# A change to a kernel

A Trainium2 kernel in raw Bass. Each change is traced through the code before it is run; then its result is given, and at the end why.

## The inputs

From the reference program:

~~~python
D_MODEL = 1024
BATCH = 1
SEQ = 512
DEPTH = 1
PLE_DIM = 256
MIX_WIDTH = D_MODEL
ATTN_WIDTH = MIX_WIDTH // 2
SGU_WIDTH = MIX_WIDTH - ATTN_WIDTH
HEAD_DIM = 64
N_ATTN_HEADS = ATTN_WIDTH // HEAD_DIM
N_SGU_GROUPS = 4
SGU_GROUP_DIM = SGU_WIDTH // N_SGU_GROUPS
SGU_CHUNK = 128
DILATION_PAIRS = ((128, 1), (512, 4), (2048, 16))
QBLK = 128
D_FF = ((8 * D_MODEL + 3 * 256 - 1) // (3 * 256)) * 256
PROJ_COLS = 3 * ATTN_WIDTH + 2 * SGU_WIDTH
EPS = 1e-6
NEG = -1e30
DEPTH_2 = 2
N_MIXERS = 2
N_A_LAYERS = (DEPTH_2 + 1) // 2
N_B_LAYERS = DEPTH_2 // 2
Q_BLOCK = 128
SB_HEADS = 16
SB_HEAD_DIM = D_MODEL // SB_HEADS
DSA_HEADS = 16
DSA_LATENT = 128
DSA_V_DIM = D_MODEL // DSA_HEADS
IDX_HEADS = 8
IDX_DIM = 64
TOPK_MAX = 256
DSA_IN = DSA_HEADS * DSA_LATENT + DSA_LATENT + IDX_HEADS * IDX_DIM + IDX_DIM + IDX_HEADS
NUM_BUCKETS = 32
MAX_DISTANCE = 128
FFN_DIM = 2816
CONV_W = 3
RMS_EPS = 1e-6
NEG_2 = -1e30
_drawn_inputs = setup_inputs
def setup_inputs(seed=0):
    out = dict(first_inputs(seed))
    for name, value in second_inputs(seed + 1).items():
        if name != "x":
            out[name + "_2"] = value
    return out
def setup_inputs(seed=0):
    import zlib
    import numpy as np
    out = dict(_drawn_inputs(seed))
    spreads = {}
    factors = {'sgu_ln_g': 3.478,
     'sgu_ln_b': 6.822,
     'b_pe_gate': 8.0,
     'ada_b_2': 6.372,
     'norm_mix_2': 6.356,
     'norm_ffn_2': 4.896,
     'dsa_q_norm_2': 8.0,
     'dsa_k_norm_2': 8.0,
     'rel_bias_2': 5.067,
     'ffn_conv_b_2': 8.0}
    for name, (base, spread) in spreads.items():
        noise = np.random.default_rng([zlib.crc32(name.encode()), seed]).standard_normal(out[name].shape)
        drawn = base * np.exp(spread * noise) if base else spread * noise
        out[name] = __import__('jax').numpy.asarray(drawn.astype(out[name].dtype))
    for name, factor in factors.items():
        out[name] = (out[name] * factor).astype(out[name].dtype)
    return out
~~~

## The kernel

This version passes the check below. Parts that the changes do not touch are left out, as marked.

~~~python
from contextlib import ExitStack
import math
import numpy as np
import concourse.bass as bass
from concourse import mybir
F32 = mybir.dt.float32
F32R = mybir.dt.float32r
BF16 = mybir.dt.bfloat16
U32 = mybir.dt.uint32
ACT = mybir.ActivationFunctionType
ALU = mybir.AluOpType
P = 128
S = 512
D = 1024
DC = D // P
TT = S // P
ATT = 512
A_HEADS, A_HD = 8, 64
GROUPS = 4
# ... lines 20 to 22 left out
B_HEADS, B_HD = 16, 64
D_HEADS, D_LAT, D_V = 16, 128, 64
IDX_HEADS, IDX_DIM = 8, 64
TOPK = 128
# ... lines 27 to 31 left out
RAW = 4
SPLIT = 2
MOD = 6 * DC
# ... lines 35 to 40 left out
START, _n = {}, 0
for _name, _count in PHASES:
    START[_name] = _n
    _n += _count
N_BLOCKS = _n
# ... lines 46 to 57 left out
SPLIT_AT, _n = {}, 0
for _name, _count in SPLITS:
    SPLIT_AT[_name] = _n
# ... lines 61 to 63 left out
X_AT = {"post_mix": 0, "post_ffn": 8, "pe_gate": 16, "out2": 24, "down2": 32, "out3": 40, "down3": 48}
# ... lines 65 to 74 left out
def two_blocks(nc, x_in, p_in, vecs_in, stream_in, ada_in, consts_in, bias_in, onehot_in, rel_in, wi_in,
               sgu_g_in, sgu_b_in, bs_in, ws_in, c_in, scratch, out):
    ctx = ExitStack()
    def sb(name, shape, dt=F32, stack=None):
        return (stack or ctx).enter_context(nc.sbuf_tensor(name, shape, dt))
    def sem(name):
        return ctx.enter_context(nc.semaphore(name))
    with ctx:
        x = sb("x", [P, DC, S])
        a_hi = sb("a_hi", [P, DC, S], F32R)
        a_lo = sb("a_lo", [P, DC, S], F32R)
        raw = sb("raw", [P, RAW, BLOCK])
        w_hi = sb("w_hi", [P, SPLIT, BLOCK], F32R)
        w_lo = sb("w_lo", [P, SPLIT, BLOCK], F32R)
        big = sb("big", [P, 24, S])
        tmp = sb("tmp", [P, 4, S])
# ... lines 91 to 95 left out
        rstd = sb("rstd", [P, S])
        vecs = sb("vecs", [P, N_VECS])
# ... lines 98 to 103 stand in the diff
        ada_part = sb("ada_part", [P, ADA_STEP])
        n_stat = 2 * D_HEADS * TT
# ... lines 106 to 111 left out
        wi_raw = sb("wi_raw", [P, DC * IDX_HEADS])
        wi_hi = sb("wi_hi", [P, DC, IDX_HEADS], F32R)
# ... lines 114 to 121 left out
        with ExitStack() as second:
            probs_t = sb("probs_t", [P, 4, S], F32, second)
# ... lines 124 to 132 left out
        bank = [ctx.enter_context(nc.psum_tensor(f"bank{i}", [P, S], F32)) for i in range(8)]
# ... lines 134 to 136 left out
        neg_ones = consts[:, 2, :]
        neg_suffix = consts[:, 3, :]
# ... lines 139 to 143 left out
        def mod(layer, which, c):
            return mods[:, layer * MOD + which * DC + c:layer * MOD + which * DC + c + 1]
# ... lines 146 to 151 stand in the diff
        block_done = sem("block_done")
        banks_free = {"act": sem("banks_free_act"), "dve": sem("banks_free_dve")}
        down_done = sem("down_done")
        down_taken = sem("down_taken")
        vecs_landed, consts_landed, x_landed, bias_landed = sem("vecs_landed"), sem("consts_landed"), sem("x_landed"), sem("bias_landed")
        rows_landed, cond_landed, p_landed, wi_landed = sem("rows_landed"), sem("cond_landed"), sem("p_landed"), sem("wi_landed")
        onehot_landed = sem("onehot_landed")
        masks_ready = sem("masks_ready")
        sq_ready, sq_added, sum_ready = sem("sq_ready"), sem("sq_added"), sem("sum_ready")
        var_ready, rstd_ready = sem("var_ready"), sem("rstd_ready")
        scaled_ready, hi_ready, lo_ready = sem("scaled_ready"), sem("hi_ready"), sem("lo_ready")
        x_ready = sem("x_ready")
        z_step, z_std, z_normed = sem("z_step"), sem("z_std"), sem("z_normed")
        ws_masked = sem("ws_masked")
        mixed_ready, mixed_step, sgu_ready = sem("mixed_ready"), sem("mixed_step"), sem("sgu_ready")
        post_step = sem("post_step")
        silu_ready, conv_base, conv_step, hidden_ready = sem("silu_ready"), sem("conv_base"), sem("conv_step"), sem("hidden_ready")
        cond_ready, ada_done, ada_copied, mods_ready = sem("cond_ready"), sem("ada_done"), sem("ada_copied"), sem("mods_ready")
        ada_landed = [sem(f"ada_landed{j}") for j in range(4)]
        pe_ready, gate_ready, gate_step = sem("pe_ready"), sem("gate_ready"), sem("gate_step")
        index_init = sem("index_init")
        rel_row, rel_copied, rel_stored, tables_landed = sem("rel_row"), sem("rel_copied"), sem("rel_stored"), sem("tables_landed")
        out_stored = sem("out_stored")
        wi_split, wi_ready, wi_taken = sem("wi_split"), sem("wi_ready"), sem("wi_taken")
        relu_ready, index_ready, index_added = sem("relu_ready"), sem("index_ready"), sem("index_added")
# ... lines 177 to 266 left out
        def pe_attention(pe, sems, units, queries, keys, values, probs, mask, evacuated):
            n = len(units)
            for step in range(n + 3):
                if step < n:
                    h, i = units[step]
                    cols = P * (i + 1)
# ... lines 273 to 278 left out
                    m.then_inc(sems["scores"], 1)
# ... lines 280 to 298 left out
        def dve_attention(v, sems, units, tables, base, low=None):
            for step in range(len(units) + 5):
                if low is not None and step >= 5 and units[step - 5][0] % 2 and units[step - 5][1] == TT - 1:
                    low(v, units[step - 5][0] // 2)
                if step < len(units):
                    u = step
                    h, i = units[u]
                    cols = P * (i + 1)
                    v.wait_ge(sems["scores"], u + 1)
# ... lines 308 to 311 left out
                if 1 <= step <= len(units):
                    u = step - 1
                    h, i = units[u]
                    cols = P * (i + 1)
                    v.wait_ge(sems["exp"], u + 1)
# ... lines 317 to 320 left out
        def act_attention(a, sems, units, probs, base, evacuate):
            for step in range(len(units) + 3):
                if step < len(units):
                    u = step
                    h, i = units[u]
                    cols = P * (i + 1)
                    a.wait_ge(sems["masked"], u + 1)
                    a.activation(tmp[:, u % 4, 0:cols], tmp[:, u % 4, 0:cols], ACT.Exp, bias=neg_max[:, base + u:base + u + 1],
                                 scale=-1.0, accum_out=den[:, base + u:base + u + 1]).then_inc(sems["exp"], 1)
                if 1 <= step <= len(units):
                    u = step - 1
                    h, i = units[u]
                    cols = P * (i + 1)
# ... lines 334 to 336 left out
                    a.activation(probs(u)[:, 0:cols], bank[(3, 5)[u % 2]][:, 0:cols], ACT.Copy).then_inc(sems["copied"], 1)
                if step >= 3:
                    u = step - 3
                    h, i = units[u]
# ... lines 341 to 442 stand in the diff
                k = k0 + c
                if waits is not None:
# ... lines 445 to 469 left out
        def dve_scale_split(v, name, split, chunks, srcs, gain, shift=None, first=0):
# ... lines 471 to 499 left out
        def dve_split_hidden(v, name):
            for t in range(FC):
                v.wait_ge(hi_ready, SPLIT_AT[name] + t + 1)
                v.tensor_tensor(a_lo[:, t % 4, :], big[:, t, :], f32(a_hi[:, t % 4, :]), ALU.subtract).then_inc(lo_ready, 1)
        def wait_down(e, n, c):
            if c < DC - 1:
                e.wait_ge(down_done, (DC - 1) * n + c + 1)
            else:
                e.wait_ge(block_done, START[("down1", "down2", "down3")[n]] + FC)
        block = ctx.enter_context(nc.Block())
        @block.sync
        def _(sp):
# ... lines 512 to 515 left out
            def load(j, b):
                sp.wait_ge(split_ready, b - (RAW - 1))
                sp.dma_start(raw[:, j, :], stream_in[bass.ds(b, 1)].rearrange("o p n -> (o p) n")).then_inc(raw_landed[j], 16)
            with sp.Fori(1, N_BLOCKS // RAW) as r:
                for j in range(RAW):
                    load(j, r * RAW + j)
            for b in range(N_BLOCKS // RAW * RAW, N_BLOCKS):
                load(b % RAW, b)
            for c in range(DC):
                sp.wait_ge(x_ready, X_AT["down3"] + c + 1)
                sp.dma_start(out[:, c, :], x[:, c, :]).then_inc(out_stored, 16)
# ... lines 527 to 534 stand in the diff
                pool.sem_inc(split_begun, 1)
# ... lines 536 to 551 stand in the diff
                m = pe.matmul(bank[5 + n][0:D_HEADS, 0:SPAN // 2], big_flat[0:BUCKETS, 20 * S + SPAN:20 * S + SPAN + D_HEADS],
                              big_flat[0:BUCKETS, 20 * S + n * (SPAN // 2):20 * S + (n + 1) * (SPAN // 2)], start=True, stop=True)
# ... lines 554 to 558 left out
            pe.wait_ge(z_normed, 2 * 16 + TT)
            pe.wait_ge(ws_masked, 1)
            for g in range(GROUPS):
                if g == 3:
                    pe.wait_ge(mixed_step, 1)
                for i in range(TT):
                    m = pe.matmul(bank[5 + g % 3][:, i * P:(i + 1) * P], big[:, 16 + i, g * P:(g + 1) * P], ws[:, g, :],
                                  start=True, stop=True)
                m.then_inc(mixed_ready, 1)
            pe_tiles(pe, "k")
            pe_token_tiles(pe, "v")
# ... lines 570 to 578 stand in the diff
            pe_tiles(pe, "out1", SPLIT_AT["sgu"])
            pe_sum(pe, 24, 3)
            pe_sum(pe, 32, 4)
            pe_tiles(pe, "gu1", SPLIT_AT["pre_ffn"])
# ... lines 583 to 586 left out
            pe.wait_ge(lo_ready, SPLIT_AT["p"] + 2)
            for b in range(2):
                s = (START["pe_proj"] + b) % SPLIT
                pe.wait_ge(split_ready, START["pe_proj"] + b + 1)
                for t in range(4):
                    pe.wait_ge(*freed("pe_proj", 4 * b + t - 3))
                    for k in range(2):
                        o = (2 * t + k) * P
                        m = pe_three_passes(pe, bank[t][:], w_hi[:, s, o:o + P], w_lo[:, s, o:o + P],
                                            a_hi[:, 4 + k, :], a_lo[:, 4 + k, :], k == 0, k == 1)
                    if t < 3:
                        m.then_inc(pe_ready, 1)
                m.then_inc(block_done, 1)
            pe_tiles(pe, "pe_gate", SPLIT_AT["pe_gate"])
            pe_sum(pe, 48, 6)
            pe_tiles(pe, "bq", SPLIT_AT["mix0"])
# ... lines 603 to 608 stand in the diff
            pe_tiles(pe, "gu2", SPLIT_AT["ffn0"])
            pe_down(pe, "down2", 1)
            pe_sum(pe, 64, 8)
            pe_tiles(pe, "qi", SPLIT_AT["mix1"])
            pe_tiles(pe, "ki")
            pe.wait_ge(wi_split, 2)
            for t in range(TT):
                for k in range(DC):
                    m = pe_three_passes(pe, bank[7][:, t * 8:(t + 1) * 8], a_hi[:, k, t * P:(t + 1) * P],
                                        a_lo[:, k, t * P:(t + 1) * P], wi_hi[:, k, :], wi_lo[:, k, :], k == 0, k == DC - 1)
            m.then_inc(wi_ready, 1)
            def index_scores(n):
                i, h = 1 + n // IDX_HEADS, n % IDX_HEADS
# ... lines 622 to 633 stand in the diff
                    pe.wait_ge(qvar_ready, 2 * m - 1)
                pe.matmul(sum_bank[:], ones, tmp[:, m % 2, :], start=True, stop=True).then_inc(qsum_ready, 1)
            pe_begin(pe, "lat")
            pe_tile(pe, "lat", 0, 0)
            for i in range(D_HEADS):
                pe_tile(pe, "dq", i % 4, i, first_bank=1)
                head_sum(i)
                for n in range(4 * i, min(4 * i + 4, 3 * IDX_HEADS)):
                    index_scores(n)
            head_sum(D_HEADS)
# ... lines 644 to 646 left out
            pe.wait_ge(split_ready, START["uv"] + 1)
# ... lines 648 to 654 left out
            m.then_inc(block_done, 1)
            pe.wait_ge(*freed("uv", 8))
            pe.wait_ge(selected, 4)
            pe_attention(pe, d_sems, d_units,
                         lambda h, i: big[:, h, i * P:(i + 1) * P],
                         lambda h, cols: k_lat[:, 0:cols],
                         lambda h, j: big[:, 16 + 2 * j + h // 8, 64 * (h % 8):64 * (h % 8) + 64],
                         lambda u: probs_t[:, u % 4, :],
                         lambda i, cols: not_selected[:, i, 0:cols],
                         lambda c: (lo_ready, SPLIT_AT["dattn"] + c + 1))
            pe_tiles(pe, "out3", SPLIT_AT["dattn"])
            pe_sum(pe, 72, 9)
            pe_tiles(pe, "gu3", SPLIT_AT["ffn1"])
            pe_down(pe, "down3", 2)
# ... lines 669 to 674 stand in the diff
            phase = "gu2" if layer == 0 else "gu3"
            a.preload_act_table(ACT.Silu)
            with a.Fori(0, FC // 2) as r:
                for jj in range(2):
                    a.wait_ge(hidden_ready, layer * FC + jj + 1 + 2 * r)
                    for g in range(2):
                        n = 2 * jj + g
                        col = VEC["conv"] + (layer * FC + jj) * 8 + 4 * g
                        a.wait_ge(block_done, START[phase] + n + 1 + 4 * r)
                        a.activation(tmp[:, n, :], bank[n][:], ACT.Identity, bias=vecs[:, bass.ds(r * 16 + (col + 3), 1)],
                                     scale=vecs[:, bass.ds(r * 16 + (col + 2), 1)]).then_inc(conv_base, 1)
                    counter, value = freed(phase, 2 * jj + 1)
                    a.wait_ge(counter, value + 4 * r)
                    a.activation(tmp[:, 2 * jj, :], tmp[:, 2 * jj, :], ACT.Silu).then_inc(silu_ready, 1)
# ... lines 689 to 700 left out
        def _(a):
# ... lines 702 to 712 left out
            a.sem_inc(banks_free["act"], 4)
            a.sem_inc(banks_free["dve"], 4)
# ... lines 715 to 719 left out
            for n in range(2):
                a.activation(y_flat[0:D_HEADS, n * (SPAN // 2):(n + 1) * (SPAN // 2)], bank[5 + n][0:D_HEADS, 0:SPAN // 2],
                             ACT.Copy).then_inc(rel_copied, 1)
            a.wait_ge(rel_copied, 2)
            a.dma_start(scratch, y_flat[0:D_HEADS, 0:SPAN]).then_inc(rel_stored, 16)
            for t in range(TT):
                act_tile(a, "z", t, START["z"] + 3, big[:, 16 + t, :], ACT.Gelu_apprx_tanh)
            for c in range(4):
                act_tile(a, "u", c, START["u"] + c, big[:, 12 + c, :], ACT.Gelu_apprx_tanh)
# ... lines 729 to 731 left out
            for n in range(4):
                ada_load(a, n, n)
# ... lines 734 to 745 stand in the diff
            act_rstd(a, 1)
            act_high(a, "sgu", 4, first=4)
            def a_evacuate(a, c):
                a.activation(big[:, c, :], bank[6 + c % 2][:], ACT.Copy).then_inc(a_sems["evac"], 1)
            act_attention(a, a_sems, a_units, lambda u: y[:, u % 4, :], 0, a_evacuate)
            act_squares(a, "attn", [big[:, c, :] for c in range(4)], lambda c: (a_sems["evac"], c + 1))
            act_rstd(a, 2)
            act_high(a, "attn", 4)
            act_stream_squares(a, "post_mix", 4, lambda c: a.wait_ge(block_done, START["out1"] + c + 1), banks_free["act"])
# ... lines 755 to 759 left out
            with a.Fori(0, FC // 2) as r:
                for jj in range(2):
# ... lines 762 to 764 left out
                    a.wait_ge(block_done, START["gu1"] + 2 * jj + 1 + 4 * r)
                    a.activation(tmp[:, 2 * jj, :], bank[2 * jj][:], ACT.Silu).then_inc(silu_ready, 1)
            act_split_hidden(a, "down1")
            a.wait_ge(p_landed, 16)
            for k in range(2):
                a.activation(a_hi[:, 4 + k, :], big[:, 22 + k, :], ACT.Copy).then_inc(hi_ready, 1)
# ... lines 771 to 773 left out
            for c in range(DC):
                if c % 4 < 3:
                    a.wait_ge(pe_ready, 3 * (c // 4) + c % 4 + 1)
                else:
                    a.wait_ge(block_done, START["pe_proj"] + c // 4 + 1)
                a.activation(big[:, c, :], bank[c % 4][:], ACT.Copy).then_inc(banks_free["act"], 1)
            for c in range(DC):
                a.wait_ge(x_ready, X_AT["post_ffn"] + c + 1)
                a.activation(a_hi[:, c, :], x[:, c, :], ACT.Copy).then_inc(hi_ready, 1)
            for c in range(DC):
                if c >= 4:
                    a.wait_ge(x_ready, X_AT["pe_gate"] + c - 3)
                act_tile(a, "pe_gate", c, START["pe_gate"] + c, tmp[:, c % 4, :], ACT.Sigmoid, bias=vec("b_pe_gate", c))
            act_x_squares(a, "mix0", "pe_gate")
            act_rstd(a, 6)
# ... lines 789 to 801 stand in the diff
                a.dma_start(dst[:], src).then_inc(tables_landed, 16)
            act_x_squares(a, "ffn0", "out2")
# ... lines 804 to 807 left out
            act_x_squares(a, "mix1", "down2")
            act_rstd(a, 8)
# ... lines 810 to 816 stand in the diff
            def head_square(m):
                b = START["lat"] if m == 0 else START["dq"] + m - 1
                a.wait_ge(block_done, b + 1)
                if m >= 2:
                    a.wait_ge(qsum_ready, m - 1)
                a.activation(tmp[:, m % 2, :], bank[m % 4][:], ACT.Square).then_inc(qsq_ready, 1)
# ... lines 823 to 827 left out
            def index_relu(n):
                cols = P * (2 + n // IDX_HEADS)
                a.wait_ge(index_ready, n + 1)
                if n >= 4:
                    a.wait_ge(index_added, n - 3)
                a.activation(probs_t[:, n % 4, 0:cols], bank[5 + n % 3][:, 0:cols], ACT.Relu).then_inc(relu_ready, 1)
            head_square(0)
            a.activation(lat_hi[:], bank[0][:], ACT.Copy).then_inc(lat_split, 1)
# ... lines 836 to 872 left out
        def dve_conv(v, layer):
            phase = "gu2" if layer == 0 else "gu3"
            with v.Fori(0, FC // 2) as r:
                for jj in range(2):
                    for g in range(2):
# ... lines 878 to 880 left out
                        v.scalar_tensor_tensor(tmp[:, n, 1:S], bank[n][:, 0:S - 1], vecs[:, bass.ds(r * 16 + (col + 1), 1)],
                                               tmp[:, n, 1:S], ALU.mult, ALU.add).then_inc(conv_step, 1)
                        v.wait_ge(conv_step, layer * 2 * FC + n + 1 + 4 * r)
                        v.scalar_tensor_tensor(tmp[:, n, 2:S], bank[n][:, 0:S - 2], vecs[:, bass.ds(r * 16 + col, 1)],
                                               tmp[:, n, 2:S], ALU.mult, ALU.add).then_inc(banks_free["dve"], 1)
# ... lines 886 to 888 left out
                    v.tensor_tensor(big[:, bass.ds(r * 2 + jj, 1), :].rearrange("p o s -> p (o s)"), tmp[:, 2 * jj, :],
                                    tmp[:, 2 * jj + 1, :], ALU.mult).then_inc(hidden_ready, 1)
        def dve_residual(v, update, layer, which, ready, n):
            for c in range(DC):
                ready(c)
                v.scalar_tensor_tensor(x[:, c, :], bank[c % n][:], mod(layer, which, c), x[:, c, :], ALU.mult,
                                       ALU.add).then_inc(x_ready, 1)
        @block.vector
        def _(v):
# ... lines 898 to 903 stand in the diff
            v.wait_ge(rows_landed, 64)
            v.tensor_tensor(ws[:], ws[:], upper.unsqueeze(1).broadcast_to([P, GROUPS, P]), ALU.mult).then_inc(ws_masked, 1)
            for t in range(TT):
                v.wait_ge(*freed("z", t + 1))
                for g in range(GROUPS):
# ... lines 909 to 917 left out
            for n in range(16):
                t, g = n // 4, n % 4
                zg = big[:, 16 + t, g * P:(g + 1) * P]
                v.tensor_scalar(zg, zg, z_mv[:, n, 0:1], z_rstd[:, n:n + 1], ALU.subtract, ALU.mult).then_inc(z_normed, 1)
            for t in range(TT):
                zt = big[:, 16 + t, :].rearrange("p (g i) -> p g i", g=GROUPS)
                v.wait_ge(z_normed, 16 + 4 * t + 4)
                v.tensor_tensor(zt, zt, sgu_g[:].unsqueeze(1).broadcast_to([P, GROUPS, P]), ALU.mult).then_inc(z_step, 1)
# ... lines 926 to 974 left out
            for n in range(4):
                layer, which = n // 2, (1, 4)[n % 2]
                name = ("norm_mix_2", "norm_ffn_2")[n % 2]
                at = layer * MOD + which * DC
# ... lines 979 to 981 left out
            for k in range(2):
                v.wait_ge(hi_ready, SPLIT_AT["p"] + k + 1)
                v.tensor_tensor(a_lo[:, 4 + k, :], big[:, 22 + k, :], f32(a_hi[:, 4 + k, :]), ALU.subtract).then_inc(lo_ready, 1)
            dve_norm_x(v, "post_ffn")
            dve_post_norm(v, "post_ffn", 1)
            for c in range(DC):
                v.wait_ge(hi_ready, SPLIT_AT["pe_gate"] + c + 1)
                v.tensor_tensor(a_lo[:, c, :], x[:, c, :], f32(a_hi[:, c, :]), ALU.subtract).then_inc(lo_ready, 1)
            for c in range(DC):
                v.wait_ge(*freed("pe_gate", c + 1))
                v.tensor_tensor(tmp[:, c % 4, :], tmp[:, c % 4, :], big[:, c, :], ALU.mult).then_inc(gate_step, 1)
                v.wait_ge(gate_step, c + 1)
                v.tensor_tensor(x[:, c, :], x[:, c, :], tmp[:, c % 4, :], ALU.add).then_inc(x_ready, 1)
            dve_norm_x(v, "mix0")
# ... lines 996 to 1001 stand in the diff
            dve_conv(v, 0)
            dve_split_hidden(v, "down2")
# ... lines 1004 to 1006 left out
            v.wait_ge(wi_landed, 16)
            v.tensor_copy(wi_hi[:].rearrange("p k h -> p (k h)"), wi_raw[:]).then_inc(wi_split, 1)
# ... lines 1009 to 1014 stand in the diff
            v.tensor_copy(not_selected[:, 0, 0:P], causal).then_inc(selected, 1)
            v.tensor_scalar(kq_gain[:], vec("dsa_k_norm_2", 0), vec("dsa_q_norm_2", 0), D_LAT ** -0.5, ALU.mult, ALU.mult).then_inc(lat_split, 1)
            def index_add(n):
                i, h = 1 + n // IDX_HEADS, n % IDX_HEADS
                cols = P * (i + 1)
# ... lines 1020 to 1026 stand in the diff
                                       ALU.mult, ALU.add).then_inc(index_added, 1)
            def top_round(n):
# ... lines 1029 to 1037 stand in the diff
                v.match_replace(scores, top8[:], scores, TAKEN).then_inc(top_step, 1)
# ... lines 1039 to 1046 stand in the diff
                    v.wait_ge(qrstd_ready, m)
                v.tensor_scalar(var[:], sum_bank[:], 1.0 / D_LAT, EPS, ALU.mult, ALU.add).then_inc(qvar_ready, 1)
                v.wait_ge(qvar_ready, 2 * m + 1)
                v.reciprocal(var[:], var[:]).then_inc(qvar_ready, 1)
                if m == 0:
                    v.wait_ge(lat_split, 2)
                    v.tensor_tensor(lat_lo[:], bank[0][:], f32(lat_hi[:]), ALU.subtract).then_inc(lat_split, 1)
# ... lines 1054 to 1063 stand in the diff
                else:
                    v.tensor_tensor(big[:, m - 1, :], bank[m % 4][:], rstd[:], ALU.mult).then_inc(banks_free["dve"], 1)
            v.wait_ge(tables_landed, 32)
            dve_attention(v, d_sems, d_units, lambda h, cols: (y if h < 8 else bias)[:, h % 8, cols - 1::-1], n_stat // 2,
                          low=lambda v, c: dve_low_of_bank(v, "dattn", c, bank[6 + c % 2]))
            dve_residual(v, "out3", 1, 2, lambda c: v.wait_ge(block_done, START["out3"] + c + 1), 4)
# ... lines 1070 to 1108 left out
def weight_stream(a):
# ... lines 1110 to 1114 left out
    ki = dsa[:, o3:o4]
# ... lines 1116 to 1120 left out
        "pe_gate": tile_blocks(a["w_pe_gate"][0]),
        "bq": tile_blocks(sb_in[:, 0:D]), "bk": tile_blocks(sb_in[:, D:2 * D]), "bv": token_blocks(sb_in[:, 2 * D:3 * D]),
        "out2": tile_blocks(a["sb_w_out_2"][0]),
# ... lines 1124 to 1169 left out
~~~

## The check

Each version is built for the chip and then run in the instruction-level simulator with its race detector on. The run must end, and the outputs must be finite and agree with the reference within bounds. A version can fail by a data race, a semaphore race, a deadlock, NaN or inf, wrong values, a read of memory that it has not written, or a refusal by the build. The simulator fills memory that was never written with NaN and refuses most reads of bytes that still belong to an earlier tile.

## Change 1, to the kernel above

~~~diff
--- before.py
+++ after.py
@@ -98,6 +98,8 @@
         consts = sb("consts", [P, len(CONSTS), P])
         ident_b = sb("ident_b", [P, P], BF16)
         strict_b = sb("strict_b", [P, P], BF16)
+        neg_ones_r = sb("neg_ones_r", [P, P], F32R)
+        neg_suffix_r = sb("neg_suffix_r", [P, P], F32R)
         mods = sb("mods", [P, 2 * MOD])
         gains = sb("gains", [P, 4, DC])
         kq_gain = sb("kq_gain", [P, 1])
@@ -146,6 +148,7 @@
         def f32(ap):
             return ap.bitcast(F32)
         raw_landed = [sem(f"raw_landed{j}") for j in range(RAW)]
+        zeroed = sem("zeroed")
         split_begun = sem("split_begun")
         high_ready = sem("high_ready")
         split_ready = sem("split_ready")
@@ -341,102 +344,116 @@
                     if h % 2 and i == TT - 1:
                         a.wait_ge(sems["out"], u + 1)
                         evacuate(a, h // 2)
-        b_z, b_neg, b_exp, b_ln, b_sp, b_e, b_a, b_out = (
-            sem(f"b_{k}") for k in ("scores", "neg_abs", "exp", "ln", "softplus", "logits", "weights", "out"))
+        b_z, b_neg, b_exp, b_ln, b_sp, b_hi, b_lo, b_e, b_a, b_out, b_evac = (
+            sem(f"b_{k}") for k in ("scores", "neg_abs", "exp", "ln", "softplus", "high", "low", "logits", "weights", "out", "evac"))
         B_PLACE = [(0, 0), (1, 0), (2, 0), (1, 384)]
         B_COLS = [S, S, 256]
+        B_ORDER = (1, 2, 0)
+        B_TILES = {1: (1, 3), 2: (2,), 0: (0,)}
         y_flat = y[:].rearrange("p c s -> p (c s)")
         bias_flat = bias[:].rearrange("p c s -> p (c s)")
+        hi_flat = a_hi[:].rearrange("p c s -> p (c s)")
+        lo_flat = a_lo[:].rearrange("p c s -> p (c s)")
         def b_bank(h, n):
             return bank[((0, 1, 2), (3, 5, 6))[h % 2][n]]
-        def soft_buf(h, n, cols=None, at=0):
-            o = (h % 3) * 1280 + n * S + at
-            return y_flat[:, o:o + (B_COLS[n] if cols is None else cols)]
+        def b_slice(flat, slots, h, n, cols=None, at=0):
+            o = (h % slots) * 1280 + n * S + at
+            return flat[:, o:o + (B_COLS[n] if cols is None else cols)]
+        def soft_buf(h, n):
+            return b_slice(y_flat, 3, h, n)
+        def sp_high(h, n, cols=None, at=0):
+            return b_slice(hi_flat, 2, h, n, cols, at)
+        def sp_low(h, n, cols=None, at=0):
+            return b_slice(lo_flat, 2, h, n, cols, at)
         def weight_buf(h, n, cols=None, at=0):
-            o = (h % 3) * 1280 + n * S + at
-            return bias_flat[:, o:o + (B_COLS[n] if cols is None else cols)]
+            return b_slice(bias_flat, 3, h, n, cols, at)
+        def b_values(h, j):
+            return (tmp, probs_t)[h // 8][:, j, P * (h % 8 // 2):P * (h % 8 // 2) + P]
         def pe_stick(pe):
             for step in range(B_HEADS + 2):
                 if step < B_HEADS:
                     h = step
-                    if h >= 2:
-                        pe.wait_ge(b_a, 3 * (h - 1))
-                    rows = slice(64 * (h % 2), 64 * (h % 2) + 64)
-                    for j in (0, 1, 3, 2):
-                        n, at = B_PLACE[j]
-                        w = S - P * j
-                        pe.matmul(b_bank(h, n)[:, at:at + w], big[rows, 8 + h // 2, j * P:(j + 1) * P],
-                                  big[rows, h // 2, j * P:S], start=j != 3, stop=True, skip_group_check=True)
-                        m = pe.matmul(b_bank(h, n)[:, at:at + P], ident_b[:], strict_b[:], start=False, stop=True,
-                                      skip_group_check=True)
-                    m.then_inc(b_z, 1)
+                    for n in B_ORDER:
+                        if h >= 2:
+                            pe.wait_ge(b_a, 3 * (h - 2) + B_ORDER.index(n) + 1)
+                        for j in B_TILES[n]:
+                            at = B_PLACE[j][1]
+                            w = S - P * j
+                            pe.matmul(b_bank(h, n)[:, at:at + w], big[:, 16 + h // 2, j * P:(j + 1) * P],
+                                      big[:, h, j * P:S], start=j != 3, stop=True, skip_group_check=True)
+                            m = pe.matmul(b_bank(h, n)[:, at:at + P], ident_b[:], strict_b[:], start=False, stop=True,
+                                          skip_group_check=True)
+                        m.then_inc(b_z, 1)
                 if 1 <= step <= B_HEADS:
                     h = step - 1
-                    pe.wait_ge(b_sp, 3 * (h + 1))
-                    for j in range(TT):
-                        n, at = B_PLACE[j]
-                        for j2 in range(j, TT):
-                            n2, at2 = B_PLACE[j2]
-                            w = S - P * j2
-                            m = pe.matmul(b_bank(h, n)[:, at + P * (j2 - j):at + P * (j2 - j) + w],
-                                          neg_suffix if j2 == j else neg_ones, soft_buf(h, n2, w, at2),
-                                          start=False, stop=True, skip_group_check=True)
-                    m.then_inc(b_e, 1)
+                    for n in B_ORDER:
+                        pe.wait_ge(b_lo, 3 * h + (3 if n == 0 else 2))
+                        for j in B_TILES[n]:
+                            at = B_PLACE[j][1]
+                            for j2 in range(j, TT):
+                                n2, at2 = B_PLACE[j2]
+                                w = S - P * j2
+                                for part in (sp_high, sp_low):
+                                    m = pe.matmul(b_bank(h, n)[:, at + P * (j2 - j):at + P * (j2 - j) + w],
+                                                  (neg_suffix_r if j2 == j else neg_ones_r)[:], part(h, n2, w, at2),
+                                                  start=False, stop=True, skip_group_check=True)
+                        m.then_inc(b_e, 1)
                 if step >= 2:
                     h = step - 2
                     pe.wait_ge(b_a, 3 * (h + 1))
-                    if h >= 4 and h % 2 == 0:
-                        pe.wait_ge(lo_ready, SPLIT_AT["battn"] + h // 2 - 1)
-                    o = bank[(4, 7)[(h // 2) % 2]]
+                    if h >= 2:
+                        pe.wait_ge(b_evac, h - 1)
+                    o = bank[(4, 7)[h % 2]]
                     for j in range(TT):
                         n, at = B_PLACE[j]
                         w = S - P * j
-                        m = pe.matmul(o[64 * (h % 2):64 * (h % 2) + 64, P * j:S], big[:, 16 + 2 * j + h // 8, 64 * (h % 8):64 * (h % 8) + 64],
-                                      weight_buf(h, n, w, at), start=j == 0, stop=j == TT - 1)
+                        m = pe.matmul(o[:, P * j:S], b_values(h, j), weight_buf(h, n, w, at), start=j == 0, stop=j == TT - 1)
                     m.then_inc(b_out, 1)
         def dve_stick(v):
-            for step in range(B_HEADS + 4):
+            for step in range(B_HEADS + 1):
                 if step < B_HEADS:
                     h = step
-                    v.wait_ge(b_z, h + 1)
-                    if h >= 3:
-                        v.wait_ge(b_e, h - 2)
-                    for n in range(3):
+                    for n in B_ORDER:
+                        v.wait_ge(b_z, 3 * h + B_ORDER.index(n) + 1)
+                        if h >= 3 and n == 1:
+                            v.wait_ge(b_lo, 3 * (h - 2))
                         v.tensor_scalar(soft_buf(h, n).bitcast(U32), b_bank(h, n)[:, 0:B_COLS[n]].bitcast(U32), 0x80000000, None,
                                         ALU.bitwise_or).then_inc(b_neg, 1)
                 if 1 <= step <= B_HEADS:
                     h = step - 1
-                    for n in range(3):
-                        v.wait_ge(b_ln, 3 * h + n + 1)
+                    for n in B_ORDER:
+                        v.wait_ge(b_ln, 3 * h + B_ORDER.index(n) + 1)
                         v.scalar_tensor_tensor(soft_buf(h, n), b_bank(h, n)[:, 0:B_COLS[n]], 0.0, soft_buf(h, n),
                                                ALU.max, ALU.add).then_inc(b_sp, 1)
-                if step >= 4 and (step - 4) % 2:
-                    c = (step - 4) // 2
-                    dve_low_of_bank(v, "battn", c, bank[(4, 7)[c % 2]])
+                        if h >= 2 and n == 1:
+                            v.wait_ge(b_e, 3 * (h - 1))
+                        v.wait_ge(b_sp, 3 * h + B_ORDER.index(n) + 1)
+                        v.tensor_copy(sp_high(h, n), soft_buf(h, n)).then_inc(b_hi, 1)
         def dve_low_of_bank(v, name, c, b):
             v.wait_ge(hi_ready, SPLIT_AT[name] + c + 1)
             v.tensor_tensor(a_lo[:, c, :], b[:], f32(a_hi[:, c, :]), ALU.subtract).then_inc(lo_ready, 1)
         def act_stick(a):
-            for step in range(B_HEADS + 4):
+            for step in range(B_HEADS + 3):
                 if step < B_HEADS:
                     h = step
-                    for n in range(3):
-                        a.wait_ge(b_neg, 3 * h + n + 1)
+                    for k, n in enumerate(B_ORDER):
+                        a.wait_ge(b_neg, 3 * h + k + 1)
                         a.activation(soft_buf(h, n), soft_buf(h, n), ACT.Exp).then_inc(b_exp, 1)
-                    for n in range(3):
-                        a.wait_ge(b_exp, 3 * h + n + 1)
+                    for k, n in enumerate(B_ORDER):
+                        a.wait_ge(b_exp, 3 * h + k + 1)
                         a.activation(soft_buf(h, n), soft_buf(h, n), ACT.Ln, bias=1.0).then_inc(b_ln, 1)
                 if 1 <= step <= B_HEADS:
                     h = step - 1
-                    a.wait_ge(b_e, h + 1)
-                    if h >= 3:
-                        a.wait_ge(b_out, h - 2)
-                    for n in range(3):
+                    for k, n in enumerate(B_ORDER):
+                        a.wait_ge(b_e, 3 * h + k + 1)
+                        if h >= 3 and k == 0:
+                            a.wait_ge(b_out, h - 2)
                         a.activation(weight_buf(h, n), b_bank(h, n)[:, 0:B_COLS[n]], ACT.Exp).then_inc(b_a, 1)
-                if step >= 4 and (step - 4) % 2:
-                    c = (step - 4) // 2
-                    a.wait_ge(b_out, 2 * c + 2)
-                    a.activation(a_hi[:, c, :], bank[(4, 7)[c % 2]][:], ACT.Copy).then_inc(hi_ready, 1)
+                if step >= 3:
+                    h = step - 3
+                    rows = slice(64 * (h % 2), 64 * (h % 2) + 64)
+                    a.wait_ge(b_out, h + 1)
+                    a.activation(big[rows, h - h % 2, :], bank[(4, 7)[h % 2]][rows, :], ACT.Copy).then_inc(b_evac, 1)
         def act_squares(a, name, srcs, waits):
             k0 = NORMS[name][0]
             for c, src in enumerate(srcs):
@@ -527,8 +544,7 @@
             sp.wait_ge(out_stored, 16 * DC)
         @block.gpsimd
         def _(pool):
-            def split(j, b, turn, wait=True):
-                s = j % SPLIT
+            def split(j, s, b, turn, wait=True):
                 pool.wait_ge(raw_landed[j], turn * 16 + 16)
                 if wait:
                     pool.wait_ge(block_done, b - (SPLIT - 1))
@@ -536,16 +552,37 @@
                 pool.tensor_scalar(w_hi[:, s, :], raw[:, j, :], 1.0, 1.0, ALU.mult, ALU.mult).then_inc(high_ready, 1)
                 pool.wait_ge(high_ready, b + 1)
                 pool.tensor_tensor(w_lo[:, s, :], raw[:, j, :], f32(w_hi[:, s, :]), ALU.subtract).then_inc(split_ready, 1)
-            for j in range(RAW):
-                split(j, j, 0, wait=j >= SPLIT)
-            with pool.Fori(1, N_BLOCKS // RAW) as r:
-                for j in range(RAW):
-                    split(j, r * RAW + j, r)
-            for b in range(N_BLOCKS // RAW * RAW, N_BLOCKS):
-                split(b % RAW, b, b // RAW)
+            def split_stream(first, end):
+                turns = (end - first) // RAW
+                with pool.Fori(0, turns) as r:
+                    for j in range(first, first + RAW):
+                        split(j % RAW, j % SPLIT, r * RAW + j, r + j // RAW)
+                for b in range(first + turns * RAW, end):
+                    split(b % RAW, b % SPLIT, b, b // RAW)
+            pool.memset(big[64:P, 0:A_HEADS:2, :], 0.0).then_inc(zeroed, 1)
+            pool.wait_ge(zeroed, 1)
+            pool.memset(big[0:64, 1:A_HEADS:2, :], 0.0).then_inc(zeroed, 1)
+            pool.wait_ge(zeroed, 2)
+            for b in range(SPLIT):
+                split(b, b, b, 0, wait=False)
+            split_stream(SPLIT, START["bq"] + SPLIT)
+            pool.wait_ge(x_ready, X_AT["pe_gate"] + DC)
+            pool.wait_ge(split_ready, START["bq"] + SPLIT)
+            pool.memset(big[64:P, 0:B_HEADS:2, :], 0.0).then_inc(zeroed, 1)
+            pool.wait_ge(zeroed, 3)
+            pool.memset(big[0:64, 1:B_HEADS:2, :], 0.0).then_inc(zeroed, 1)
+            pool.wait_ge(zeroed, 4)
+            split_stream(START["bq"] + SPLIT, START["out2"] + SPLIT)
+            for h in range(B_HEADS):
+                for n in (1, 2, 0):
+                    pool.wait_ge(b_hi, 3 * h + (1, 2, 0).index(n) + 1)
+                    if h >= 2 and n == 1:
+                        pool.wait_ge(b_e, 3 * (h - 1))
+                    pool.tensor_tensor(sp_low(h, n), soft_buf(h, n), f32(sp_high(h, n)), ALU.subtract).then_inc(b_lo, 1)
+            split_stream(START["out2"] + SPLIT, N_BLOCKS)
         @block.tensor
         def _(pe):
-            pe.wait_ge(masks_ready, 2)
+            pe.wait_ge(masks_ready, 4)
             pe.wait_ge(onehot_landed, 32)
             big_flat = big[:].rearrange("p c s -> p (c s)")
             for n in range(2):
@@ -570,9 +607,10 @@
             pe_sum(pe, 12, 1)
             pe.wait_ge(*freed("v", 4))
             pe.wait_ge(mixed_step, 4)
+            pe.wait_ge(zeroed, 2)
             pe_attention(pe, a_sems, a_units,
-                         lambda h, i: big[64 * (h % 2):64 * (h % 2) + 64, h // 2, i * P:(i + 1) * P],
-                         lambda h, cols: big[64 * (h % 2):64 * (h % 2) + 64, 4 + h // 2, 0:cols],
+                         lambda h, i: big[:, h, i * P:(i + 1) * P],
+                         lambda h, cols: big[:, 16 + h // 2, 0:cols],
                          lambda h, j: big[:, 8 + j, h * A_HD:(h + 1) * A_HD],
                          lambda u: y[:, u % 4, :], None, lambda c: (a_sems["evac"], c + 1))
             pe_sum(pe, 16, 2)
@@ -603,6 +641,7 @@
             pe_tiles(pe, "bk")
             pe_token_tiles(pe, "bv", 2)
             pe.wait_ge(*freed("bv", 8))
+            pe.wait_ge(zeroed, 4)
             pe_stick(pe)
             pe_tiles(pe, "out2", SPLIT_AT["battn"])
             pe_sum(pe, 56, 7)
@@ -622,12 +661,13 @@
                 cols = P * (i + 1)
                 if n == 0:
                     pe.wait_ge(*freed("ki", 1))
+                    pe.wait_ge(index_init, 8)
                 if n == 2:
                     pe.wait_ge(wi_taken, 1)
                 if n >= 3:
                     pe.wait_ge(relu_ready, n - 2)
-                pe.matmul(bank[5 + n % 3][:, 0:cols], big[64 * (h % 2):64 * (h % 2) + 64, 16 + h // 2, i * P:(i + 1) * P],
-                          big[64 * (h % 2):64 * (h % 2) + 64, 20, 0:cols], start=True, stop=True).then_inc(index_ready, 1)
+                pe.matmul(bank[5 + n % 3][:, 0:cols], big[:, 16 + h // 2, i * P:(i + 1) * P], tmp[:, 2 + h % 2, 0:cols],
+                          start=True, stop=True).then_inc(index_ready, 1)
             def head_sum(m):
                 pe.wait_ge(qsq_ready, m + 1)
                 if m:
@@ -669,6 +709,12 @@
         def act_tile(a, name, n, b, dst, func=ACT.Copy, **kw):
             a.wait_ge(block_done, b + 1)
             a.activation(dst, bank[n % 4][:], func, **kw).then_inc(banks_free["act"], 1)
+        def act_query_pair(a, name, c, scale):
+            a.wait_ge(block_done, START[name] + c + 1)
+            for half in range(2):
+                rows = slice(64 * half, 64 * half + 64)
+                m = a.activation(big[rows, 2 * c + half, :], bank[c % 4][rows, :], ACT.Copy, scale=scale)
+            m.then_inc(banks_free["act"], 1)
         def ada_load(a, n, m):
             a.dma_start(y_flat[:, m * D:(m + 1) * D], ada_in[bass.ds(n, 1)].rearrange("o p k -> (o p) k")).then_inc(ada_landed[m], 16)
         def act_conv(a, layer):
@@ -734,12 +780,13 @@
             a.wait_ge(z_step, 33)
             a.activation(z_rstd[:], z_rstd[:], ACT.Sqrt).then_inc(z_std, 1)
             for c in range(4):
-                act_tile(a, "q", c, START["q"] + c, big[:, c, :], ACT.Copy, scale=A_HD ** -0.5)
+                act_query_pair(a, "q", c, A_HD ** -0.5)
             for n in range(4, ADA_STEP):
                 a.wait_ge(ada_done, n - 3)
                 ada_load(a, n, n - 4)
+            a.wait_ge(mixed_ready, GROUPS)
             for c in range(4):
-                act_tile(a, "k", c, START["k"] + c, big[:, 4 + c, :])
+                act_tile(a, "k", c, START["k"] + c, big[:, 16 + c, :])
             act_squares(a, "sgu", [big[:, 12 + c, :] for c in range(4)], lambda c: (sgu_ready, c + 1))
             for t in range(TT):
                 act_tile(a, "v", t, START["v"] + 3, big[:, 8 + t, :])
@@ -789,13 +836,17 @@
             a.wait_ge(mods_ready, 1)
             act_high(a, "mix0", DC, shift=lambda c: mod(0, 0, c))
             for c in range(8):
-                act_tile(a, "bq", c, START["bq"] + c, big[:, c, :], ACT.Copy, scale=B_HD ** -0.5)
+                act_query_pair(a, "bq", c, B_HD ** -0.5)
             for c in range(8):
-                act_tile(a, "bk", c, START["bk"] + c, big[:, 8 + c, :])
+                act_tile(a, "bk", c, START["bk"] + c, big[:, 16 + c, :])
             for h in range(2):
                 for t in range(TT):
-                    act_tile(a, "bv", t, START["bv"] + 4 * h + 3, big[:, 16 + 2 * t + h, :])
+                    act_tile(a, "bv", t, START["bv"] + 4 * h + 3, (tmp, probs_t)[h][:, t, :])
             act_stick(a)
+            a.wait_ge(b_e, 3 * B_HEADS)
+            for c in range(DC):
+                a.wait_ge(b_evac, 2 * c + 2)
+                a.activation(a_hi[:, c, :], big[:, 2 * c, :], ACT.Copy).then_inc(hi_ready, 1)
             a.wait_ge(b_out, B_HEADS)
             for n, dst in enumerate((y, bias)):
                 src = bass.AP(tensor=scratch.tensor, offset=8 * n * SPAN, ap=[[1, P], [SPAN, 8], [1, S]])
@@ -810,7 +861,9 @@
             act_high(a, "mix1", DC, shift=lambda c: mod(1, 0, c))
             for c in range(4):
                 act_tile(a, "qi", c, START["qi"] + c, big[:, 16 + c, :])
-            act_tile(a, "ki", 0, START["ki"], big[:, 20, :])
+            a.wait_ge(block_done, START["ki"] + 1)
+            a.activation(tmp[0:64, 2, :], bank[0][0:64, :], ACT.Copy)
+            a.activation(tmp[64:P, 3, :], bank[0][64:P, :], ACT.Copy).then_inc(banks_free["act"], 1)
             a.wait_ge(wi_ready, 1)
             a.activation(wi[:].rearrange("p t h -> p (t h)"), bank[7][:, 0:TT * IDX_HEADS], ACT.Copy,
                          scale=IDX_HEADS ** -0.5).then_inc(wi_taken, 1)
@@ -898,6 +951,8 @@
             v.wait_ge(consts_landed, 16)
             v.tensor_copy(ident_b[:], ident).then_inc(masks_ready, 1)
             v.tensor_copy(strict_b[:], strict).then_inc(masks_ready, 1)
+            v.tensor_copy(neg_ones_r[:], neg_ones).then_inc(masks_ready, 1)
+            v.tensor_copy(neg_suffix_r[:], neg_suffix).then_inc(masks_ready, 1)
             dve_norm_x(v, "pre_mix")
             v.wait_ge(vecs_landed, 16)
             dve_scale_split(v, "pre_mix", "pre_mix", DC, lambda c: x[:, c, :], lambda c: vec("ln_pre_mix", c))
@@ -996,6 +1051,9 @@
             v.wait_ge(mods_ready, 5)
             dve_scale_split(v, "mix0", "mix0", DC, lambda c: x[:, c, :], lambda c: gains[:, 0, c:c + 1], lambda c: mod(0, 0, c))
             dve_stick(v)
+            for c in range(DC):
+                v.wait_ge(hi_ready, SPLIT_AT["battn"] + c + 1)
+                v.tensor_tensor(a_lo[:, c, :], big[:, 2 * c, :], f32(a_hi[:, c, :]), ALU.subtract).then_inc(lo_ready, 1)
             dve_residual(v, "out2", 0, 2, lambda c: v.wait_ge(block_done, START["out2"] + c + 1), 4)
             dve_norm_x(v, "ffn0")
             dve_scale_split(v, "ffn0", "ffn0", DC, lambda c: x[:, c, :], lambda c: gains[:, 1, c:c + 1], lambda c: mod(0, 3, c))
@@ -1009,6 +1067,8 @@
             v.wait_ge(wi_split, 1)
             v.tensor_tensor(wi_lo[:].rearrange("p k h -> p (k h)"), wi_raw[:], f32(wi_hi[:]).rearrange("p k h -> p (k h)"),
                             ALU.subtract).then_inc(wi_split, 1)
+            v.memset(tmp[64:P, 2, :], 0.0).then_inc(index_init, 1)
+            v.memset(tmp[0:64, 3, :], 0.0).then_inc(index_init, 1)
             for i in range(1, TT):
                 v.memset(big[:, 20 + i, 0:i * P], 0.0).then_inc(index_init, 1)
                 v.tensor_copy(big[:, 20 + i, i * P:(i + 1) * P], causal).then_inc(index_init, 1)
@@ -1020,7 +1080,7 @@
                 v.wait_ge(relu_ready, n + 1)
                 if n == 0:
                     v.wait_ge(wi_taken, 1)
-                    v.wait_ge(index_init, 6)
+                    v.wait_ge(index_init, 8)
                 else:
                     v.wait_ge(index_added, n)
                 v.scalar_tensor_tensor(big[:, 20 + i, 0:cols], probs_t[:, n % 4, 0:cols], wi[:, i, h:h + 1], big[:, 20 + i, 0:cols],
@@ -1029,9 +1089,9 @@
                 i, turn = 1 + n // (TOPK // 8), n % (TOPK // 8)
                 cols = P * (i + 1)
                 scores = big[:, 20 + i, 0:cols]
-                if n == 0:
-                    v.wait_ge(index_added, 3 * IDX_HEADS)
-                else:
+                if turn == 0:
+                    v.wait_ge(index_added, i * IDX_HEADS)
+                if n:
                     v.wait_ge(top_step, 2 * n)
                 v.max(top8[:], scores).then_inc(top_step, 1)
                 v.wait_ge(top_step, 2 * n + 1)
@@ -1039,8 +1099,8 @@
                 if turn == TOPK // 8 - 1:
                     v.wait_ge(top_step, 2 * n + 2)
                     v.tensor_scalar(not_selected[:, i, 0:cols], scores, TAKEN, NEG, ALU.not_equal, ALU.mult).then_inc(selected, 1)
-            rounds = 3 * (TOPK // 8)
-            taken = 0
+            rounds = [0, 0, 0, 4, 4, 4, 4] + [3] * 8 + [4] * 2
+            assert sum(rounds) == 3 * (TOPK // 8)
             for m in range(D_HEADS + 1):
                 v.wait_ge(qsum_ready, m + 1)
                 if m:
@@ -1054,10 +1114,8 @@
                 for n in range(4 * m - 4, min(4 * m, 3 * IDX_HEADS)):
                     if n >= 0:
                         index_add(n)
-                share = -(-(rounds - taken) // (D_HEADS + 1 - m)) if m > 6 else 0
-                for n in range(taken, taken + share):
+                for n in range(sum(rounds[:m]), sum(rounds[:m + 1])):
                     top_round(n)
-                taken += share
                 v.wait_ge(qrstd_ready, m + 1)
                 if m == 0:
                     v.scalar_tensor_tensor(k_lat[:], bank[0][:], kq_gain[:, 0:1], rstd[:], ALU.mult, ALU.mult).then_inc(banks_free["dve"], 1)
~~~

### Trace

1. The hunks in order.
   - Tensors `neg_ones_r`, `neg_suffix_r`: 512 B per partition each. Semaphore `zeroed`.
   - Stick block: new `b_hi`, `b_lo`, `b_evac`; order (1, 2, 0); softplus split into `a_hi`/`a_lo`; values from `tmp`/`probs_t`; output banks 4/7 alternate per head; evacuation into `big`.
   - Pool: `split` takes slot `s`, `split_stream`, four memsets of `big`, the `sp_low` loop.
   - PE: `masks_ready` 4, waits on `zeroed`, full-partition operands, index keys in `tmp[:, 2:4]`.
   - ACT: `act_query_pair`, k to `big[16+c]` after `mixed_ready`, bk to 16..23, bv to `tmp`/`probs_t`, a final copy to `a_hi`, ki in two halves.
   - DVE: two mask copies, the battn low parts, two memsets of `tmp`, `index_init` 8, the `rounds` list.

2. `split_stream(2, bq+2)`: j = 2, 3, 4, 5 give raw slots 2, 3, 0, 1, split slots 0, 1, 0, 1, and turns r, r, r+1, r+1. Block b = 4r+j lands on turn b//4, so `turn * 16 + 16` is right. The second and third calls use the same arithmetic with j near `first`, and the remainder starts at `first + turns * RAW`. Does the pause before the stick hang? The last block split is out2+1, which waits for `block_done` ≥ out2; that is every bv block, which PE issues before `pe_stick`. The pause before the memset needs x_ready 24, which comes from the gate and does not need bq. No cycle.

3. Zero rows. The memsets clear rows 64..127 of even chunks and rows 0..63 of odd chunks. `act_query_pair` writes rows 0..63 of chunk 2c and rows 64..127 of 2c+1, so the two never share bytes, although no wait orders them. PE waits `zeroed` 2 and 4 before reading. In the second round chunks 0..7 were last read by the gate product; `x_ready` 24 closes that, and the hidden tiles ended before pe_proj.

4. Keys of A go to `big[16+c]`, where z was. `a.wait_ge(mixed_ready, GROUPS)` means all four groups have been read. PE's g == 3 needs `mixed_step` 1 from DVE, before the k tiles, so the wait is met. `a_evacuate` writes chunk c after head 2c+1; chunk c holds head c ≤ 2c+1, already scored. Sound.

5. In `act_query_pair` the first activation has no increment; does the second's increment cover it? The Trainium skill says ScalarE's queue is strict FIFO, and both go to the same engine one after the other; the count stays at one per tile, as `freed` expects. The ki pair has the same form. This remains a small open point, since the page speaks of the queue rather than of each completion.

6. Stick, PE scores. Head h writes group h%2. Bank 1 takes tiles 1 and 3: tile 1 starts (0..383), and tile 3 at 384 has start=False onto cleared bits, which overwrites. Head 2, n = 1 waits `b_a` ≥ 1, head 0's bank 1; n = 0 waits 3. DVE's earlier reads of that bank precede `b_sp`, `b_hi`, `b_lo`, `b_e` and `b_a`.

7. Stick, the sums. For n = 1, `b_lo` ≥ 3h+2 means softplus parts 1 and 2 are split; tiles 1 and 3 use j2 in 1, 2, 3, places n = 1, 2, 1. Bank 2 uses 2 and 1. Bank 0 waits 3h+3 and uses all. DVE may still read bank 0 while PE writes bank 1: different banks. ACT exponentiates bank 1 at `b_e` 3h+1 while PE goes on in bank 2. No collision.

8. Slot reuse. `soft_buf` has 3 slots (3840 of 4096 columns): head 3 waits `b_lo` ≥ 3, head 0's three lows, the last readers. `sp_high` and `sp_low` have 2 slots (2560 of 4096): head 2 waits `b_e` ≥ 3. For heads 0 and 1 the mix0 operands were read by bv, which precedes `b_z` on PE. `weight_buf` head 3 waits `b_out` 1. Each copy to `sp_high` waits on `b_sp` first.

9. Cycle test at step s. DVE neg(s) needs z(s), which needs a(s-2), which needs e(s-2), which needs lo(s-2), made from DVE step s-1. PE e(s-1) needs lo(s-1), from DVE step s after neg(s), and z(s) comes earlier on PE. PE out(h) at step h+2 needs evac(h-2), on ACT at step h+1, which needs out(h-2) from PE step h. At the end, h = 15 evacuates at ACT step 18 of range 19. No loop.

10. Output. `o[:, P*j:S]` multiplies the 128-column pair, and evacuation takes only the rows of head h's parity into chunk 2c, whose query (head 2c) is spent. `b_evac` ≥ h-1 frees bank (4,7)[h%2]. `a_hi` is rewritten after `b_e` 48, so all split parts have been read; `b_evac` 2c+2 covers both halves. DVE's low part waits for the corresponding `hi_ready`.

11. bv in `tmp` and `probs_t`: each is written after its four bv blocks complete, hence after the mix0 operands were used. `probs_t` comes from a stack scope that may share bytes with layer A tensors, but those declarations are left out; ACT writes all four chunks before PE reads them, behind `freed("bv", 8)`. The columns `P*(h%8//2)` select the head pair.

12. Mask copies: four `masks_ready` increments against PE's wait of 4, and F32R is written by a rounding copy. The added 1 KiB is small against SBUF, though the total cannot be formed.

13. Index keys. `tmp` 2 holds key rows 0..63 with zeros above and `tmp` 3 the reverse; the former code already read keys from both halves of the ki tile. DVE's memsets and `causal` copies make 2 + 6 = 8 increments, matching PE and DVE waits. `head_square` uses only `tmp` 0 and 1. Do mix1 readers of `tmp` 2/3 remain? Lines 1004 to 1006 are left out; the printed position after the mix1 work shows no remaining reader.

14. Rounds: 4*4 + 8*3 + 2*4 = 48 = 3*16, with 17 entries. At m = 3, twelve adds have been issued and i = 1 needs 8. At m = 7 round 16 begins i = 2, which needs 16 of 24. Round 32 needs 24. `top_step` 2n orders the reuse of `top8`. The adds to chunk 22 at m = 3 do not touch chunk 21.

15. No step ends in a failure. The riskiest new access is the reuse of `a_hi`/`a_lo` as softplus parts while PE still multiplies them; `b_e` ≥ 3(h-1) and `b_e` 48 close it. What remains is the uncounted first half in `act_query_pair`, unseen tensor space, and rounding from F32R parts, which the high and low pair keeps small. The forecast is that the version passes.

Verdict before the run: it passes the check (chance of passing: 77 in 100).

### Result

The version passed the check.

## Why change 1 passed

A near version failed with a data race:

~~~text
RaceCondition: Serialization hazard (Pool instruction with Q7 core 0 writing SBUF partitions 64-79 then Pool instruction with Q7 core 4 writing SBUF partitions 64-79): the earlier instruction is Pool instruction #5 and engine Pool is only synchronized with Pool instructions through #4 when the current instruction issues; two Q7 cores both reading, or both writing, the same 16 SBUF partitions at the same time can corrupt data and hang the Pool engine (seen on trn2 hardware). Make the Pool engine wait for the earlier instruction's completion before it issues the current one.
Earlier instruction:
[cut]
~~~

From that version to this one:

~~~diff
--- before.py
+++ after.py
@@ -561,11 +561,16 @@
                     split(b % RAW, b % SPLIT, b, b // RAW)
             pool.memset(big[64:P, 0:A_HEADS:2, :], 0.0).then_inc(zeroed, 1)
+            pool.wait_ge(zeroed, 1)
             pool.memset(big[0:64, 1:A_HEADS:2, :], 0.0).then_inc(zeroed, 1)
+            pool.wait_ge(zeroed, 2)
             for b in range(SPLIT):
                 split(b, b, b, 0, wait=False)
             split_stream(SPLIT, START["bq"] + SPLIT)
             pool.wait_ge(x_ready, X_AT["pe_gate"] + DC)
+            pool.wait_ge(split_ready, START["bq"] + SPLIT)
             pool.memset(big[64:P, 0:B_HEADS:2, :], 0.0).then_inc(zeroed, 1)
+            pool.wait_ge(zeroed, 3)
             pool.memset(big[0:64, 1:B_HEADS:2, :], 0.0).then_inc(zeroed, 1)
+            pool.wait_ge(zeroed, 4)
             split_stream(START["bq"] + SPLIT, START["out2"] + SPLIT)
             for h in range(B_HEADS):
~~~

The likeliest break is on Pool, where the four memsets of half the partitions stand next to the 128-partition `split` instructions. The deciding rule comes from the message: two Q7 cores must not both write the same 16 partitions at the same time. Different buffers do not help, since the hazard goes by partitions.

Cores count from the operand's start. `pool.memset(big[64:P, 0:A_HEADS:2, :], 0.0)` therefore has core 0 on partitions 64-79, while `pool.tensor_scalar(w_hi[:, s, :], ...)` has core 4 there. The message names that shape: core 0 writing 64-79, then core 4. The pair is likely the first memset and the first split write, because the memset of rows 0 to 63 never reaches partition 64 and a number as low as #5 comes long before the second round, which follows the splits of all blocks up to the second bq block. The Trainium skill agrees that consecutive Pool instructions are no barrier between cores.

In this version `pool.wait_ge(zeroed, 1)` and `pool.wait_ge(zeroed, 2)` make the memsets finish before the first split. In the second round `pool.wait_ge(split_ready, START["bq"] + SPLIT)` covers the opposite order, split then memset, and the waits for 3 and 4 cover the return to splitting. Omitting only the second-round waits was not run. The simulator's pass does not show how a chip would behave.

The trace in hindsight. The forecast was right, but the trace never tested the Pool neighbours, where the near version failed. Step 3 compares bytes only, and step 15 names `a_hi`/`a_lo` as the riskiest access.

Step 3 is false in "although no wait orders them": in the first round every q block is split after `pool.wait_ge(zeroed, 2)`, and in the second the bq blocks from the third on are split after `pool.wait_ge(zeroed, 4)`; only the first two bq pairs lack that order.

The slot, semaphore and round counts of steps 2, 6 to 10 and 14 recount correctly. Steps 11 and 13 leaned on left-out lines. The result settles, for the checker, step 5's single increment for two activations and the fit in space.

To carry over. When a change adds Pool instructions whose operands start at partition 64 beside ones that start at 0, map the Q7 cores of each neighbouring pair from their start partitions and find a completion wait wherever different cores write the same 16 partitions, even in different buffers.
